# A change to a kernel

A Trainium2 kernel in raw Bass. Each change is traced through the code before it is run; then its result is given, and at the end why.

## The inputs

From the reference program:

~~~python
D_MODEL = 1024
BATCH = 1
SEQ = 1024
DEPTH = 1
D_HEAD = 64
N_HEADS_TOTAL = D_MODEL // D_HEAD
D_MIX = N_HEADS_TOTAL * D_HEAD
N_HEADS_DSA = N_HEADS_TOTAL // 2
N_HEADS_FOX = N_HEADS_TOTAL - N_HEADS_DSA
N_IDX_HEADS = 4
D_IDX = 64
TOP_K_MAX = 256
ROPE_THETA = 500000.0
ROT_DIM = D_HEAD // 4
ROT_DIM_IDX = D_IDX // 4
D_FF = ((8 * D_MODEL // 3 + 255) // 256) * 256
BLOCK_Q_FOX = 128
BLOCK_Q_DSA = 64
N_MOD = 6
RMS_EPS = 1e-6
SPLIT_SIZES = (
    N_HEADS_DSA * D_HEAD,
    N_HEADS_DSA * D_HEAD,
    N_HEADS_DSA * D_HEAD,
    N_IDX_HEADS * D_IDX,
    D_IDX,
    N_IDX_HEADS,
    N_HEADS_FOX * D_HEAD,
    N_HEADS_FOX * D_HEAD,
    N_HEADS_FOX * D_HEAD,
    N_HEADS_FOX,
)
D_IN = int(sum(SPLIT_SIZES))
SPLIT_POINTS = [int(v) for v in np.cumsum(SPLIT_SIZES)[:-1]]
kernel_name = "hymba_dsa_fox_adaln_block"
_drawn_inputs = setup_inputs
def setup_inputs(seed: int = 0) -> dict:
    key = jax.random.key(seed)
    ks = jax.random.split(key, 16)
    f32 = jnp.float32
    nrm = lambda k, shape, s: jax.random.normal(k, shape, f32) * s
    x = jax.random.normal(ks[0], (BATCH, SEQ, D_MODEL), f32)
    c = jax.random.normal(ks[1], (BATCH, D_MODEL), f32)
    offset = jax.random.randint(ks[2], (BATCH, 1), 0, 1024, dtype=jnp.int32)
    positions = (offset + jnp.arange(SEQ, dtype=jnp.int32)[None, :]).astype(jnp.int32)
    return {
        "x": x,
        "c": c,
        "positions": positions,
        "ada_w": nrm(ks[3], (DEPTH, D_MODEL, N_MOD * D_MODEL), 0.5 * D_MODEL ** -0.5),
        "ada_b": nrm(ks[4], (DEPTH, N_MOD * D_MODEL), 0.02),
        "norm_attn_g": 1.0 + nrm(ks[5], (DEPTH, D_MODEL), 0.02),
        "w_in": nrm(ks[6], (DEPTH, D_MODEL, D_IN), D_MODEL ** -0.5),
        "b_forget": 2.0 + nrm(ks[7], (DEPTH, N_HEADS_FOX), 0.5),
        "dsa_norm_g": 1.0 + nrm(ks[8], (DEPTH, N_HEADS_DSA * D_HEAD), 0.02),
        "fox_norm_g": 1.0 + nrm(ks[9], (DEPTH, N_HEADS_FOX * D_HEAD), 0.02),
        "w_out": nrm(ks[10], (DEPTH, D_MIX, D_MODEL), D_MIX ** -0.5),
        "norm_ffn_g": 1.0 + nrm(ks[11], (DEPTH, D_MODEL), 0.02),
        "w_gate": nrm(ks[12], (DEPTH, D_MODEL, D_FF), D_MODEL ** -0.5),
        "w_up": nrm(ks[13], (DEPTH, D_MODEL, D_FF), D_MODEL ** -0.5),
        "w_down": nrm(ks[14], (DEPTH, D_FF, D_MODEL), D_FF ** -0.5),
        "final_norm_g": 1.0 + nrm(ks[15], (D_MODEL,), 0.02),
    }
def setup_inputs(seed=0):
    import zlib
    import numpy as np
    out = dict(_drawn_inputs(seed))
    spreads = {}
    factors = {'norm_attn_g': 4.594,
     'dsa_norm_g': 8.0,
     'fox_norm_g': 8.0,
     'norm_ffn_g': 8.0,
     'final_norm_g': 2.867}
    for name, (base, spread) in spreads.items():
        noise = np.random.default_rng([zlib.crc32(name.encode()), seed]).standard_normal(out[name].shape)
        drawn = base * np.exp(spread * noise) if base else spread * noise
        out[name] = __import__('jax').numpy.asarray(drawn.astype(out[name].dtype))
    for name, factor in factors.items():
        out[name] = (out[name] * factor).astype(out[name].dtype)
    return out
~~~

## The kernel

This version passes the check below. Parts that the changes do not touch are left out, as marked.

~~~python
from contextlib import ExitStack
import numpy as np
import concourse.bass as bass
from concourse import mybir
F32 = mybir.dt.float32
F32R = mybir.dt.float32r
I32 = mybir.dt.int32
ALU = mybir.AluOpType
ACT = mybir.ActivationFunctionType
P = 128
SEQ = 1024
D = 1024
TT = SEQ // P
KT = D // P
DH = 64
NH = 8
IH = 4
ROT = DH // 4
HALF = ROT // 2
TOPK = min(256, SEQ // 4)
# ... lines 21 to 25 left out
BANK = 512
GW = NH * DH
IDXW = IH * DH + DH + IH + NH
COL_IDX = 3 * GW
COL_FOX = COL_IDX + IH * DH + DH + IH
# ... lines 31 to 35 left out
SIGN_TILES = (6, 7)
BISECT = len(EXPONENTS) + MANTISSA
# ... lines 38 to 44 stand in the diff
N_OUT = KT
FIRST_TOPK = TOPK // P
UNITS = 2 * NH * TT
# ... lines 48 to 55 left out
    step, at = 0, first_score + COUNT_TILE
# ... lines 57 to 64 left out
    for ch in range(1, NC):
# ... lines 66 to 76 left out
INV_FREQ = np.float32(THETA) ** (-np.arange(0, ROT, 2, dtype=np.float32) / ROT)
TWO_PI_A = 6.28125
# ... lines 79 to 85 stand in the diff
MOD_SLOT = [n % 2 if n < 4 else (n + 2) % 4 if n < 28 else 2 + n % 2 for n in range(4 * KT)]
MOD_PREV = [max((m for m in range(n) if MOD_SLOT[m] == MOD_SLOT[n]), default=None) for n in range(4 * KT)]
MOD_USES = [MOD_SLOT[:n + 1].count(MOD_SLOT[n]) for n in range(4 * KT)]
MOD_BASE = (0, 0, 2, 2)
V_PARTS = 2
PAIR = 2 * TT
N_PAIR = NH
N_GROUP = TT // 2
PAIR_PRODUCTS = [(g, j) for g in range(N_GROUP) for j in range(2 * g + 2)]
VALUE_PARTS = {(12, 2): 2, (15, 2): 4, (17, 0): 2, (18, 1): 3, (22, 1): 5, (23, 2): 4}
EVAC_AT = {PAIR * p + at: (p, half) for p in range(N_PAIR) for half, at in enumerate((17, 24))}
BACK_AT = {PAIR * p + at: (p, half) for p in range(N_PAIR) for half, at in enumerate((20, 26))}
NORM_AT = {PAIR * p + at: (p, half) for p in range(N_PAIR) for half, at in enumerate((20, 26))}
# ... lines 99 to 117 stand in the diff
N_FORM = len(FORMS)
LEFT = {"1": ((0, 0), (1, 1), 1), "2": ((1, 0), (1, 1), 1), "3": ((0, 0), None, 0), "4": ((1, 1), None, 0),
# ... lines 120 to 141 left out
DOWN = ["5", "1", "3", "2", "4", "7", "6"]
# ... lines 143 to 151 left out
DOWN_SUMS = [m for m in range(N_DOWN) if RIGHT[DOWN[m // PAIRS]][1]]
GA_BASE = 4 * [16] + 2 * [8 * (N_PROJ - PIECES)]
GB_BASE = 4 * [32] + 2 * [8 * KT]
# ... lines 155 to 161 stand in the diff
    return slice(0, BANK) if t < TT // 2 else slice(BANK, D)
DOWN_BY_V = [m for m in DOWN_SUMS if m % PAIRS % 3 == 1]
SEM_USED = 1
COPIED_OUT = {0: (2, 2), 1: (9, 1), 3: (13, 1)}
# ... lines 166 to 180 left out
    for (at, place), n in sorted(VALUE_PARTS.items()):
# ... lines 182 to 187 left out
def pair_cols(p):
    first = GW + p * 2 * DH if p < N_PAIR // 2 else (p - N_PAIR // 2) * 2 * DH
    return slice(first, first + 2 * DH)
def build(nc, x, c, positions, ada_w, ada_b, norm_attn_g, w_in, b_forget, dsa_norm_g, fox_norm_g,
          w_out, norm_ffn_g, w_gate, w_up, w_down, final_norm_g, out):
    x, c, positions, out = x[0], c[0], positions[0], out[0]
# ... lines 194 to 199 stand in the diff
    g2_dram = nc.dram_tensor("g2_scratch", (1, D), F32, kind="Internal").ap()
    gu_dram = nc.dram_tensor("gu_scratch", (len(DOWN), PAIRS, P, BANK), F32, kind="Internal").ap()
    plan = transposes_plan()
    group_no = {g: n for n, g in enumerate(plan)}
    value_at = value_plan()
    with ExitStack() as ctx:
        def sem(name):
            return ctx.enter_context(nc.semaphore(name))
        def alloc(stack, name, shape, dt=F32):
            return stack.enter_context(nc.sbuf_tensor(name, shape, dt))
        def at(kb, name, shape, dt=F32):
            with ExitStack() as s:
                if kb:
                    alloc(s, f"below_{name}", [P, int(kb * 256)])
                return alloc(s, name, shape, dt)
# ... lines 215 to 239 left out
        cosT = at(147, "cosT", [P, TT, HALF])
        sinT = at(147.25, "sinT", [P, TT, HALF])
# ... lines 242 to 247 stand in the diff
        vecs = at(184, "vecs", [6 * KT, P])
        posi = at(184.5, "posi", [TT, P], I32)
# ... lines 250 to 255 left out
        cumT = at(171, "cumT", [NH * TT, 2, P], F32R)
        ixs = at(172, "ixs", [P, 2, TT, 2, DH])
        qti = at(180, "qti", [P, IH, SEQ], F32R)
        kai = at(196, "kai", [P, SEQ], F32R)
        kbi = at(200, "kbi", [P, SEQ], F32R)
        marks_c = at(160, "marks_c", [P, 2, SEQ])
# ... lines 262 to 269 stand in the diff
        pt_a_rest = {0: (1, at(39.5, "PTa0r", [P, P])), 2: (4, at(201.5, "PTa2r", [P, 3 * P]))}
        pt_b = [at(196, "PTb0", [P, 11 * P]), at(148, "PTb1", [P, 15 * P])]
        mod23 = at(84, "mod23", [P, 2, D])
        spread = [at(88, "spread0", [P, TT, REPS, HALF]), at(192, "spread1", [P, TT, REPS, HALF])]
        marks_d = at(96, "marks_d", [P, 2, SEQ])
        adar = at(96, "adar", [P, 2, D])
        adax = at(156, "adax", [P, 2, D])
        CQ = at(104, "CQ", [P, 2, SEQ], F32R)
        CK = at(112, "CK", [P, 2, SEQ], F32R)
        strip = at(120, "strip", [P, SEQ])
        junk = at(124, "junk", [P, BANK])
        nmin = at(126, "nmin", [P, UNITS])
# ... lines 282 to 292 stand in the diff
        yl = at(72, "yl", [P, KT, SEQ], F32R)
        wo = [at(kb, f"wo{k}", [P, 2, D], F32R) for k, kb in enumerate((104, 112, 148, 196, 180, 188, 156, 172))]
        F = [at(120, "F0", [P, KT, BANK]), at(0, "F1", [P, KT, BANK])]
        xn2 = at(136, "xn2", [P, 2, D])
        XH = [at(kb, f"XH{i}", [P, KT // 2, BANK], F32R) for i, kb in enumerate((180, 196, 156))]
        XL = [at(kb, f"XL{i}", [P, KT // 2, BANK], F32R) for i, kb in enumerate((188, 148, 172))]
# ... lines 299 to 318 left out
        PS = ctx.enter_context(nc.psum_tensor("PS", [P, 8, BANK], F32))
        def pt_home(hd, g, j):
            if hd % 2:
                return pt_b[g % 2], 0
            first, rest = pt_a_rest.get(g, (TT, None))
            return (rest, first) if j >= first else (pt_a[g], 0)
        def pt_write(hd, t, j0, j1):
            home, first = pt_home(hd, t // 2, j0)
            at0 = (j0 - first) * 2 * P + (1 - t % 2) * P
            if j1 - j0 == 1:
                return home[:, at0:at0 + P]
            return home[:, at0:at0 + (2 * (j1 - j0) - 1) * P].rearrange("p (j c) -> p j c", c=P)[:, ::2, :]
        def pt_read(hd, g, j):
# ... lines 332 to 337 stand in the diff
        vec_in = sem("vec_in")
        vec_pe = sem("vec_pe")
        vec_ok = sem("vec_ok")
# ... lines 341 to 347 left out
        raw0_in = [sem(f"raw0_in{i}") for i in range(PIECES)]
        raw_in = [sem(f"raw_in{i}") for i in range(2)]
        stage_out = [sem(f"stage_out{i}") for i in range(2)]
# ... lines 351 to 378 left out
        pj_ev = sem("pj_ev")
# ... lines 380 to 385 left out
        sc_pe = sem("sc_pe")
# ... lines 387 to 397 left out
        cum_ev = sem("cum_ev")
        cumT_pe = sem("cumT_pe")
# ... lines 400 to 412 stand in the diff
        lg_done = sem("lg_done")
        ex_done = sem("ex_done")
        tp_pe = sem("tp_pe")
        tp_ev = sem("tp_ev")
# ... lines 417 to 466 left out
        def low_done(engine, m):
# ... lines 468 to 470 left out
            if by_v:
                engine.wait_ge(gb_lo_v, SEM_USED + by_v)
# ... lines 473 to 482 left out
        count = [0, 0]
# ... lines 484 to 491 left out
        def _(sp):
            def load_piece(n):
# ... lines 494 to 497 left out
                held = raw0[:, n, 0:2 * w] if ch == 0 else raw[:, n % 2, 0:2 * w]
                done = raw0_in[n] if ch == 0 else raw_in[n % 2]
                dst = held.rearrange("p (a n) -> p a n", a=2)
                src = w_in[2 * j * P:(2 * j + 2) * P, :].rearrange("(a p) n -> p a n", p=P)
                w0 = IDXW - NH if ch == 0 else GW
                sp.dma_start(dst[:, :, 0:w0], src[:, :, CHUNK_COL[ch]:CHUNK_COL[ch] + w0]).then_inc(done, 16)
                if ch == 0:
                    sp.dma_start(dst[:, :, w0:w], src[:, :, COL_F:COL_F + NH]).then_inc(done, 16)
# ... lines 506 to 509 left out
            def load_vec(row, vec):
                rows = vec.shape[0] // P
                sp.dma_start(vecs[row:row + rows, :], vec.rearrange("(k p) -> k p", p=P)).then_inc(vec_in, 16)
# ... lines 513 to 530 left out
            sp.dma_start(bfor[:], b_forget[0:1, :].to_broadcast([P, NH])).then_inc(bfor_in, 16)
            for n in range(PIECES, 2 * PIECES):
                load_piece(n)
            def load_values(p):
                cols = slice((p % 4) * 2 * DH, (p % 4 + 1) * 2 * DH)
                if p >= 2:
                    sp.wait_ge(pv_pe, N_GROUP * (p - 1))
                for part in range(V_PARTS):
                    tiles = slice(part * TT // V_PARTS, (part + 1) * TT // V_PARTS)
                    src = v_dram[p // 4].rearrange("(t p) n -> p t n", p=P)[:, tiles, cols]
# ... lines 541 to 555 stand in the diff
                    sp.wait_ge(qk_pe, TT * (hd - 1))
# ... lines 557 to 584 stand in the diff
                    sp.dma_start(cum_dram.rearrange("a h (t p) -> (h t) a p", p=P), cumT[:].bitcast(F32)).then_inc(cum_out, 16)
            def load_mod(n):
                i, k = divmod(n, KT)
                if MOD_PREV[n] is not None:
                    sp.wait_ge(md_done, MOD_PREV[n] + 1)
# ... lines 590 to 596 stand in the diff
                k = WO_ORDER[e]
                if k in wo_late:
                    sp.wait_ge(w_ready, N_PROJ + e - 1)
                    sp.wait_ge(qk_pe, (2 * NH - 1) * TT)
                    sp.dma_start(wo_late[k][:], w_out[k * P:(k + 1) * P, :]).then_inc(wo_in[e % 2], 16)
                    return
                if e >= 2:
                    sp.wait_ge(w_ready, N_PROJ + e - 1)
                else:
# ... lines 606 to 628 stand in the diff
                    sp.wait_ge(rope_out, ROPE_OUT)
# ... lines 630 to 632 left out
                while hd >= 5 and n_mod < sum(h * TT + t <= (hd + 1) * TT + 3 for h, t in MOD_AT):
# ... lines 634 to 638 left out
                if hd == 3:
                    sp.wait_ge(md_ms, 2)
# ... lines 641 to 643 left out
                if hd == 9:
                    sp.wait_ge(md_ms, 3)
                    sp.dma_start(mod23[0:1, 0, :], ada_b[5 * D:6 * D].rearrange("(a n) -> a n", a=1)).then_inc(mod_bias_in, 16)
# ... lines 647 to 658 left out
            sp.wait_ge(tp_ev, group_no["M", 3] + 1)
            sp.dma_start(g2_dram, mod23[0:1, 0, :]).then_inc(g2_out, 16)
# ... lines 661 to 671 left out
            def load_down(m):
# ... lines 673 to 679 left out
                sp.wait_ge(gu_out[form], GU_BASE[form] + 16 * (j + 1))
# ... lines 681 to 685 left out
                for e, part in enumerate(RIGHT[form][0:2]):
                    if part:
                        row, col = (2 * j + part[0]) * P, part[1] * BANK
                        sp.dma_start(rawb[m % DOWN_RAW_B][:, e, :],
                                     w_down[row:row + P, col:col + BANK]).then_inc(gb_in[m % DOWN_RAW_B], 16)
# ... lines 691 to 720 left out
            for t in range(TT - 1):
                sp.wait_ge(fin_ok, t + 1)
                sp.wait_ge(fin_half, SEM_USED + t + 1)
                sp.dma_start(out[t * P:(t + 1) * P, :], x1s[t // 4][:, t % 4, :]).then_inc(out_done, 16)
            sp.wait_ge(fin_half, SEM_USED + TT)
# ... lines 726 to 730 left out
        def _(pool):
# ... lines 732 to 735 left out
            pool.memset(sel[:, 0:sel_off(FIRST_TOPK)], 0.0).then_inc(const_st, 1)
# ... lines 737 to 744 left out
            for t in range(FIRST_TOPK):
                o = sel_off(t) + t * P
                pool.tensor_copy(sel[:, o:o + P], causal[:]).then_inc(const_ok, 1)
            def split(n, hi, lo, src, inc=1, rounded=False):
                if not rounded:
# ... lines 750 to 758 stand in the diff
                    pool.wait_ge(raw_in[n % 2], raw_target[n])
                if ch == 1 and n % PIECES == 0:
# ... lines 761 to 763 left out
                    pool.wait_ge(pj_pe, TT * (ch - 1))
# ... lines 765 to 770 stand in the diff
            pool.wait_ge(strip_ok, 1)
            pool.memset(CK[DH:DH + 4].bitcast(F32), -1.0).then_inc(strip_ok, 1)
# ... lines 773 to 808 stand in the diff
                if k < 2:
                    pool.wait_ge(qk_pe, NH * TT)
                elif k in (4, 5):
                    pool.wait_ge(rope_out, ROPE_OUT)
# ... lines 813 to 845 stand in the diff
                return rawf[mat][n][:, kh * KT // 2:(kh + 1) * KT // 2, :]
# ... lines 847 to 850 left out
            def slot_sum(m):
# ... lines 852 to 861 left out
                pool.tensor_tensor(WSf[m % N_SLOT][:], left(i, mat, a), left(i, mat, b),
                                   ALU.add if sign > 0 else ALU.subtract).then_inc(ws_sum, 1)
            def slot_low(m):
# ... lines 865 to 872 left out
                pool.tensor_tensor(lo, WSf[m % N_SLOT][:] if b else left(i, mat, a), hi.bitcast(F32),
                                   ALU.subtract).then_inc(ws_ready, 1)
# ... lines 875 to 879 left out
            def down_sum(m):
                r = rawb[m % DOWN_RAW_B]
                pool.wait_ge(gb_in[m % DOWN_RAW_B], GB_TARGET[m])
                pool.tensor_tensor(r[:, 0, :], r[:, 0, :], r[:, 1, :],
                                   ALU.add if RIGHT[DOWN[m // PAIRS]][2] > 0 else ALU.subtract).then_inc(gb_sum, 1)
            def down_part(m):
# ... lines 886 to 888 left out
                pool.tensor_tensor(b[:, 1, :], rawb[m % DOWN_RAW_B][:, 0, :], b[:, 0, :].bitcast(F32),
                                   ALU.subtract).then_inc(gb_lo, 1)
# ... lines 891 to 904 left out
        def _(act):
            act.wait_ge(vec_ok, 1)
# ... lines 907 to 952 left out
            def evac_tile(ch, t):
                q = TT * ch + t
                act.wait_ge(pj_pe, q + 1)
                if ch == 0:
                    act.mul(idxn[:, t, 0:IH * DH], PS[:, q % 4, 0:IH * DH], SOFT)
                    act.copy(idxn[:, t, IH * DH:IDXW], PS[:, q % 4, IH * DH:IDXW]).then_inc(pj_ev, 1)
# ... lines 959 to 966 stand in the diff
                    act.wait_ge(ix_pe, g + 1)
                    cols = slice(half * BANK, (half + 1) * BANK)
                    dst = kai[:, cols] if m == 0 else qti[:, m - 1, cols]
                    act.copy(dst, PS[:, 4 + g % 4, :]).then_inc(ix_ev, 1)
            def relu_scores(t, half):
                n = P * (t + 1)
                for h in range(half * IH // 2, (half + 1) * IH // 2):
                    si = IH * (t - FIRST_TOPK) + h
                    act.wait_ge(sc_pe, si + 1)
# ... lines 976 to 991 left out
            def forget():
                act.wait_ge(cum_pe, 1)
                act.copy(cumq[:], PS[:, 4, 0:NH * TT]).then_inc(cum_ev, 1)
                act.wait_ge(cumT_pe, 1)
                act.copy(cumT[:, 0, :], PS[0:NH * TT, 5, 0:P]).then_inc(cumT_ok, 1)
                act.wait_ge(cumT_ok, 2)
# ... lines 998 to 1022 left out
            def evac_group(g):
                n = group_no[g]
                act.wait_ge(tp_pe, n + 1)
                src = PS[:, 4 + n % 2, :]
                if g[0] == "C":
# ... lines 1028 to 1034 stand in the diff
                    i = g[1]
                    if i < 4:
                        act.copy((g1b[:], mod23[:, 0, :])[i // 2][:, (i % 2) * BANK:(i % 2 + 1) * BANK], src).then_inc(tp_ev, 1)
                    else:
                        part = slice(4 * (i - 4), 4 * (i - 3))
                        act.copy(modc[:, part], src[:, 0:4]).then_inc(tp_ev, 1)
                else:
# ... lines 1042 to 1044 left out
                    first, w = halves(P * (t + 1))[b]
                    if hd % 2 == 0:
                        held = N_GROUP * (p - 1) + e + 1
                    else:
                        held = N_GROUP * p + e - 1 if e >= 2 else N_GROUP * (p - 1) + e + 3
                    if held > 0:
                        act.wait_ge(pv_pe, held)
                    j0, j1 = first // P, (first + w) // P
                    if hd % 2 == 0 and t == 1:
                        act.copy(pt_write(hd, t, 0, 1), src[:, 0:P])
                        act.copy(pt_write(hd, t, 1, 2), src[:, P:2 * P]).then_inc(tp_ev, 1)
                    elif j1 - j0 == 1:
                        act.copy(pt_write(hd, t, j0, j1), src[:, 0:w]).then_inc(tp_ev, 1)
                    else:
                        act.copy(pt_write(hd, t, j0, j1), src[:, 0:w].rearrange("p (j c) -> p j c", c=P)).then_inc(tp_ev, 1)
# ... lines 1060 to 1068 left out
            def roots(kind):
                act.wait_ge(ysum, TT if kind else 3 * TT + 1)
                act.activation(stat[:, 3, kind * TT:(kind + 1) * TT], stat[:, 2, kind * TT:(kind + 1) * TT], ACT.Sqrt,
                               bias=epsc[:], scale=1.0 / GW).then_inc(yroot, 1)
# ... lines 1073 to 1077 left out
            for s in range(LAST_STEP):
# ... lines 1079 to 1090 left out
                if s == UNITS + 1:
                    act.wait_ge(w_ready, N_PROJ + N_OUT - len(wo_late))
# ... lines 1093 to 1123 left out
            def slot_high(m):
                i, mat, form = SEQ_FF[m]
                a, b, sign = LEFT[form]
                if b:
                    act.wait_ge(ws_sum, SUMS.index(m) + 1)
# ... lines 1129 to 1150 left out
            def copies(m):
                i, mat, form = SEQ_FF[m]
                C = (Cg, Cu)[mat]
# ... lines 1154 to 1169 left out
                else:
                    act.wait_ge(gs_ok, len(GU_ORDER) * i)
                    if form in ("2", "4"):
                        stored = "4" if form == "2" else "3"
                        act.wait_ge(gu_out[stored], GU_BASE[stored] + 16 * i)
                if form == "2":
                    act.copy(C["21"][:], src).then_inc(done, 1)
                    act.mul(C["22"][:], src, -1.0).then_inc(done, 1)
                else:
                    act.copy(C["11" if form == "4" else "12"][:], src).then_inc(done, 1)
# ... lines 1180 to 1260 left out
        def _(dve):
# ... lines 1262 to 1404 left out
            def count(t, op, limit):
                if n_tk >= 2:
                    dve.wait_ge(tk_st, n_tk - 1)
                did(dve.tensor_scalar(marks[0][:, n_tk % 2, 0:P * (t + 1)], view(t), limit, 0.0, op, ALU.add,
                                      accum_out=col(0, t)))
# ... lines 1410 to 1643 left out
            def halves_of(t):
                half, tt = divmod(t, TT // 2)
                rows, cols = slice(t * P, (t + 1) * P), slice(tt * P, (tt + 1) * P)
# ... lines 1647 to 1700 left out
            def combine(m):
                i, mat, form = SEQ_FF[m]
                C = (Cg, Cu)[mat]
# ... lines 1704 to 1796 left out
            def down_evac(p, tt):
# ... lines 1798 to 1801 left out
                if p in COPIED_OUT:
                    first, step = COPIED_OUT[p]
# ... lines 1804 to 1862 left out
        def _(pe):
# ... lines 1864 to 1889 left out
            def tile(ch, t, part=None, rows_of=None):
# ... lines 1891 to 1896 left out
                if q >= 4 and rows_of.start == 0:
                    pe.wait_ge(pj_ev, q - 3)
                for k in rows_of:
# ... lines 1900 to 1905 left out
                    if ch in TURNED:
                        f, half = divmod(t, 2)
                        cols = slice((k % 2) * w + f * P, (k % 2) * w + (f + 1) * P)
                        rows = slice(half * BANK, (half + 1) * BANK)
# ... lines 1910 to 1913 left out
                    rows = slice(t * P, (t + 1) * P)
# ... lines 1915 to 1944 left out
            def index_scores(t, half):
                n = P * (t + 1)
                for h in range(half * IH // 2, (half + 1) * IH // 2):
                    si = IH * (t - FIRST_TOPK) + h
                    if si < 2:
                        pe.wait_ge(ix_ev, 2 * (IH + 1))
# ... lines 1951 to 1954 left out
                    for b, w in halves(n):
                        dst = PS[:, 4 + 2 * (si % 2) + b // BANK, 0:w]
                        pe.matmul(dst, q, kai[:, b:b + w], start=True, stop=False)
                        last = pe.matmul(dst, q, kbi[:, b:b + w], start=False, stop=True)
                    last.then_inc(sc_pe, 1)
            def cumulative():
                pe.wait_ge(sc_done, IH * (TT - FIRST_TOPK))
# ... lines 1962 to 1966 left out
                pe.transpose(PS[0:NH * TT, 5, 0:P], cumq[:], ident[:]).then_inc(cumT_pe, 1)
# ... lines 1968 to 1983 left out
            def turn(g):
                n = group_no[g]
                if n >= 2:
                    pe.wait_ge(tp_ev, n - 1)
                dst = PS[:, 4 + n % 2, :]
                if g[0] == "M":
                    i = g[1]
                    pe.wait_ge(md_done, MOD_NEEDS[i])
                    if i < 4:
                        src = (g1b[:], mod23[:, 0, :])[i // 2][:, (i % 2) * BANK:(i % 2 + 1) * BANK]
                        pe.matmul(dst, ones[:], src, start=True, stop=True).then_inc(tp_pe, 1)
# ... lines 1995 to 2000 left out
                if g[0] == "C":
                    i, half = divmod(g[1], 2)
                    pe.wait_ge(spread_ok, SPREAD_OK + i + 1)
                    srcs = [spread[i][:, 4 * half + e, :, :].rearrange("p a d -> p (a d)") for e in range(4)]
                else:
                    u, b = g[1], g[2]
                    pe.wait_ge(ex_done, u + 1)
                    first, w = halves(P * (u % TT + 1))[b]
                    srcs = [LP[:, u % 3, first + i * P:first + (i + 1) * P] for i in range(w // P)]
                for i, src in enumerate(srcs):
                    last = pe.transpose(dst[:, i * P:(i + 1) * P], src, ident[:])
                last.then_inc(tp_pe, 1)
# ... lines 2013 to 2028 stand in the diff
                    pe.matmul(dst, q, KA[i][:, b:b + w], start=True, stop=False)
                    if hd < NH:
                        last = pe.matmul(dst, CQ[0:DH + 4, hd % 2, t * P:(t + 1) * P], CK[0:DH + 4, hd % 2, b:b + w],
# ... lines 2032 to 2034 left out
                last.then_inc(qk_pe, 1)
# ... lines 2036 to 2040 left out
            def values(s, place):
                p, products = value_at.get((s, place), (0, []))
                for g, j in products:
                    t = 2 * g + 1
                    if j == 0:
                        pe.wait_ge(tp_ev, group_no["T", PAIR * p + TT + t, len(halves(P * (t + 1))) - 1] + 1)
                        if g == 0:
                            pe.wait_ge(qkv_in[p % 2], 16 * V_PARTS * (p // 2 + 1))
# ... lines 2049 to 2051 left out
                    for a in range(2):
                        rows = slice(a * DH, (a + 1) * DH)
# ... lines 2054 to 2057 left out
            def turn_y(g):
# ... lines 2059 to 2062 left out
                elif g < Y_EARLY + 2:
                    pe.wait_ge(tp_ev, len(plan))
# ... lines 2065 to 2071 left out
            pe.wait_ge(cumT_ok, 2)
# ... lines 2073 to 2093 left out
            def out_part(q, ks, first, last):
                rows = slice(q // 2 * P, (q // 2 + 1) * P)
                cols = slice(q % 2 * BANK, (q % 2 + 1) * BANK)
                for k in ks:
                    if q == 0:
                        pe.wait_ge(w_ready, N_PROJ + WO_ORDER.index(k) + 1)
# ... lines 2100 to 2145 left out
            def right(form):
                first, second = slice(0, BANK), slice(BANK, SEQ)
                upper, lower = slice(0, KT // 2), slice(KT // 2, KT)
                if form in ("2", "4", "3", "5"):
                    cols = first if form in ("2", "4") else second
                    rows = upper if form in ("2", "3") else lower
# ... lines 2152 to 2161 left out
            for m, (i, mat, form) in enumerate(SEQ_FF):
# ... lines 2163 to 2170 left out
                if i == 0 and form in ("1", "6", "7"):
                    pe.wait_ge(x_lo, ("1", "6", "7").index(form) + 1)
# ... lines 2173 to 2182 left out
                if m in (4, 5):
                    product(m, slice(BANK - P, BANK)).then_inc(pr_pe, 1)
# ... lines 2185 to 2190 left out
            def down(m, tt, first, stop):
                a, b = AS[m % DOWN_SLOTS], BS[m % DOWN_SLOTS]
                rows = slice(tt * P, (tt + 1) * P)
# ... lines 2194 to 2240 left out
~~~

## The check

Each version is built for the chip and then run in the instruction-level simulator with its race detector on. The run must end, and the outputs must be finite and agree with the reference within bounds. A version can fail by a data race, a semaphore race, a deadlock, NaN or inf, wrong values, a read of memory that it has not written, or a refusal by the build. The simulator fills memory that was never written with NaN and refuses most reads of bytes that still belong to an earlier tile.

## Change 1, to the kernel above

~~~diff
--- before.py
+++ after.py
@@ -38,7 +38,7 @@
 SCORE_TILES = (0, 1, 2, 3, 5, 6)
 COUNT_TILE = 8
 SOFT = DH ** -0.5
-CHUNK_COL = [COL_IDX, COL_FOX, COL_FOX + GW, COL_FOX + 2 * GW, 0, GW, 2 * GW]
+CHUNK_COL = [COL_IDX, COL_FOX + 2 * GW, COL_FOX, COL_FOX + GW, 0, GW, 2 * GW]
 NC = len(CHUNK_COL)
 PIECES = 4
 N_PROJ = NC * PIECES
@@ -79,7 +79,7 @@
 TWO_PI_B = float(np.float32(round((2 * np.pi - 6.28125) * 2 ** 20) / 2 ** 20))
 TWO_PI_C = float(2 * np.pi - 6.28125 - round((2 * np.pi - 6.28125) * 2 ** 20) / 2 ** 20)
 ROPE_STEPS = 19
-CHOICE_TILES = ((), (1, 2, 6, 7), (1, 2, 6, 7))
+CHOICE_TILES = ((6, 7), (1, 3, 5, 6, 7), (1, 3, 5, 6, 7), (1, 4, 6, 7))
 CHOICE_LATE = {TT * hd + t: 1 for hd, tiles in enumerate(CHOICE_TILES) for t in tiles}
 MOD_TILES = {hd: (6, 7) if hd < 6 else (1, 2, 6, 7) for hd in (*range(4, 12), 13)}
 MOD_AT = [(hd, t) for hd, tiles in MOD_TILES.items() for t in tiles]
@@ -99,19 +99,19 @@
 LAST_STEP = PAIR * (N_PAIR - 1) + 28
 Y_EARLY = 2
 WO_ORDER = [0, 1, 4, 5, 6, 7, 3, 2]
-WO_HEAD = {0: 12, 1: 12, 4: 13, 5: 13, 6: 14, 7: 14}
 WO_LAST = (0, 1)
 Y_GROUPS = [(k, half) for ks in (range(KT // 2, KT), range(KT // 2)) for half in range(2) for k in ks]
 CHOICE_OPS = 8
-CHOICE_EARLY = 5 * CHOICE_OPS
+CHOICE_EARLY = 4 * CHOICE_OPS
 MOD_UNITS = [9 * TT + 3, 9 * TT + 4, 12 * TT + 4, 12 * TT + 5, 13 * TT + 4, 13 * TT + 5, 14 * TT + 5, 14 * TT + 6]
 MOD_GROUP = (4, 5, 0, 1, 6, 7, 2, 3)
 MOD_NEEDS = {0: 8, 1: 8, 2: 32, 3: 32, 4: 16, 5: 16, 6: 24, 7: 24}
-TURNED = (1, 2, 4, 5)
-VALUES = (3, 6)
-QK_BASE = {1: 0, 2: 1, 4: 2, 5: 3}
+TURNED = (2, 3, 4, 5)
+VALUES = (1, 6)
+QK_BASE = {2: 0, 3: 1, 4: 2, 5: 3}
+LOW_AHEAD = ((0, 1), (2,), (3,), (4,))
+QK_SCALE = {2: -SOFT, 3: 1.0, 4: -SOFT, 5: 1.0}
 ANGLE_UNITS = [TT + 5, TT + 6, 2 * TT + 5, 2 * TT + 6]
-ROPE_HEADS = (4, 5, 6)
 REPS = P // HALF
 PAIRS = FT // 2
 FORMS = ["2", "4", "3", "5", "1", "6", "7"]
@@ -155,7 +155,11 @@
 GB_TARGET = []
 for _m in range(N_DOWN):
     GB_TARGET.append((GB_TARGET[_m - DOWN_RAW_B] if _m >= DOWN_RAW_B else GB_BASE[_m]) + (32 if _m in DOWN_SUMS else 16))
-GU_BASE = dict(zip(DOWN, 2 * [8 * (NC - 1) * TT] + [16 * MOD_SLOT.count(0), 16 * MOD_SLOT.count(1)] + 2 * [64 * V_PARTS] + [16]))
+GU_BASE = dict(zip(DOWN, 2 * [8 * TT * (NC - 1 + len(TURNED))] + [16 * MOD_SLOT.count(0), 16 * MOD_SLOT.count(1)] + 2 * [64 * V_PARTS] + [16]))
+def stores_through(ch):
+    return 8 * TT * sum(2 if c in TURNED else 1 for c in range(1, ch + 1))
+def stores_ahead(n):
+    return sum(32 if 1 + m // TT in TURNED else 16 for m in range(n % 2, n, 2))
 def done_first(t):
     return slice(BANK, D) if t < TT // 2 else slice(0, BANK)
 def done_last(t):
@@ -194,6 +198,7 @@
     ada_w, ada_b, w_in, w_out = ada_w[0], ada_b[0], w_in[0], w_out[0]
     w_gate, w_up, w_down = w_gate[0], w_up[0], w_down[0]
     qk_dram = nc.dram_tensor("qk_scratch", (len(TURNED), GW, SEQ), F32, kind="Internal").ap()
+    qk_low_dram = nc.dram_tensor("qk_low_scratch", (len(TURNED), GW, SEQ), F32, kind="Internal").ap()
     v_dram = nc.dram_tensor("v_scratch", (len(VALUES), SEQ, GW), F32, kind="Internal").ap()
     cum_dram = nc.dram_tensor("cum_scratch", (2, NH, SEQ), F32, kind="Internal").ap()
     x1_dram = nc.dram_tensor("x1_scratch", (SEQ, D), F32, kind="Internal").ap()
@@ -242,6 +247,8 @@
         cumq = at(147.5, "cumq", [P, NH * TT])
         raw = at(148, "raw", [P, 2, D])
         stage = at(156, "stage", [P, 2, BANK])
+        stage_h = at(172, "stageh", [P, 2, BANK], F32R)
+        stage_l = at(176, "stagel", [P, 2, BANK], F32R)
         acc1 = at(160, "acc1", [P, 2 * D])
         ada1 = at(0, "ada1", [P, KT, 2 * D])
         raw0 = at(168, "raw0", [P, PIECES, D])
@@ -262,8 +269,8 @@
         rot = at(196, "rot", [P, 4, TT * (IH + 1) * HALF])
         O = at(0, "O", [P, TT, D])
         g1b = at(32, "g1b", [P, D])
-        QT = [at(kb, f"QT{i}", [P, SEQ], F32R) for i, kb in enumerate((180, 40, 52))]
-        KA = [at(kb, f"KA{i}", [P, SEQ], F32R) for i, kb in enumerate((184, 44, 56))]
+        QT = [at(kb, f"QT{i}", [P, SEQ], F32R) for i, kb in enumerate((180, 40, 52, 172))]
+        KA = [at(kb, f"KA{i}", [P, SEQ], F32R) for i, kb in enumerate((184, 44, 56, 176))]
         KB = [at(kb, f"KB{i}", [P, SEQ], F32R) for i, kb in enumerate((188, 48, 60))]
         LP = at(64, "LP", [P, 3, SEQ])
         pt_a = [at(203, "PTa0", [P, 2 * P]), at(36, "PTa1", [P, 7 * P]), at(92, "PTa2", [P, 8 * P]), at(76, "PTa3", [P, 15 * P])]
@@ -282,11 +289,11 @@
         sums = at(126.5, "sums", [P, UNITS])
         rinv = at(127, "rinv", [P, UNITS])
         modc = at(127.5, "modc", [P, 2 * KT])
-        Qd = at(172, "Qd", [P, SEQ])
-        Kd = at(176, "Kd", [P, SEQ])
         turnF = [at(156, "turnF0", [P, SEQ]), at(160, "turnF1", [P, SEQ])]
         RX = [at(180, "RX0", [P, SEQ]), at(184, "RX1", [P, SEQ])]
         RT = [at(188, "RT0", [P, SEQ]), at(192, "RT1", [P, SEQ])]
+        RL = [at(180, "RL0", [P, SEQ], F32R), at(184, "RL1", [P, SEQ], F32R)]
+        RH = [at(188, "RH0", [P, SEQ], F32R), at(192, "RH1", [P, SEQ], F32R)]
         Vn = [at(164, "Vn0", [P, TT, 2 * DH]), at(168, "Vn1", [P, TT, 2 * DH])]
         wo_late = {3: at(120, "wolate3", [P, D]), 2: at(52, "wolate2", [P, D])}
         yh = at(40, "yh", [P, KT, SEQ], F32R)
@@ -332,6 +339,8 @@
             home, first = pt_home(hd, g, j)
             at0 = (j - first) * 2 * P
             return home[:, at0:at0 + (2 * P if j <= 2 * g else P)]
+        def qk_home(hd):
+            return 0 if hd == 0 else 3 if hd == 1 else 2 - hd % 2
         def mod_weights(n):
             slot = MOD_SLOT[n]
             return (adar, adax)[slot // 2][:, slot % 2, :]
@@ -400,13 +409,10 @@
         cumT_ok = sem("cumT_ok")
         rope_d = sem("rope_d")
         rx_in, rope_out, spread_ok = vec_in, bfor_in, mod1_pe
-        RX_IN, ROPE_OUT, SPREAD_OK = 16 * 6 + 32, 16 + 32, 2
+        RX_IN, ROPE_OUT, SPREAD_OK = 16 * 6 + 64, 16 + 64, 2
         qk_in = [sem(f"qk_in{i}") for i in range(2)]
-        qk_hi = sem("qk_hi")
-        k_lo = sem("k_lo")
-        q_lo = sem("q_lo")
+        pj_lo = sem("pj_lo")
         strip_ok = sem("strip_ok")
-        cq_ready = vec_ok
         md_ms = sem("md_ms")
         md_done = sem("md_done")
         qk_pe = sem("qk_pe")
@@ -541,15 +547,22 @@
                     sp.dma_start(Vn[p % 2][:, tiles, :], src).then_inc(qkv_in[p % 2], 16)
             def load_qk(hd):
                 b, first, row = hd % 2, 0 if hd < NH else 2, hd % NH * DH
-                if hd >= 1:
-                    sp.wait_ge(k_lo, hd)
-                    sp.wait_ge(q_lo, hd)
-                for i, dst in enumerate((Qd, Kd)):
-                    for half in range(2):
-                        sp.dma_start(dst[half * DH:(half + 1) * DH, :],
-                                     qk_dram[first + i, row:row + DH, :]).then_inc(qk_in[b], 16)
-            def rope_rows(i):
-                rows = qk_dram[2:4].rearrange("c (h d) s -> (c h) d s", d=DH)
+                i = qk_home(hd)
+                if hd >= 2:
+                    sp.wait_ge(qk_pe, TT * (hd - 1))
+                q_high, q_low, k_high, k_low = (dram[first + e, row:row + DH, :] for e in range(2) for dram in (qk_dram, qk_low_dram))
+                sp.dma_start(QT[i][0:DH, :].bitcast(F32), q_high).then_inc(qk_in[b], 16)
+                sp.dma_start(KA[i][0:DH, :].bitcast(F32), k_high).then_inc(qk_in[b], 16)
+                sp.dma_start(QT[i][DH:P, :].bitcast(F32), q_low).then_inc(qk_in[b], 16)
+                sp.dma_start(KA[i][DH:P, :].bitcast(F32), k_high).then_inc(qk_in[b], 16)
+                if hd < NH:
+                    sp.dma_start(CQ[0:DH, b, :].bitcast(F32), q_high).then_inc(qk_in[b], 16)
+                    sp.dma_start(CK[0:DH, b, :].bitcast(F32), k_low).then_inc(qk_in[b], 16)
+                else:
+                    sp.dma_start(KB[i][0:DH, :].bitcast(F32), k_low).then_inc(qk_in[b], 16)
+                    sp.dma_start(KB[i][DH:P, :].bitcast(F32), k_low).then_inc(qk_in[b], 16)
+            def rope_rows(dram, i):
+                rows = dram[2:4].rearrange("c (h d) s -> (c h) d s", d=DH)
                 return rows[:, i * HALF:(i + 1) * HALF, :]
             def load_cum(hd):
                 if hd >= 2:
@@ -557,28 +570,33 @@
                 sp.dma_start(CK[DH:DH + 2, hd % 2, :].bitcast(F32), cum_dram[:, hd, :]).then_inc(ckb_in[hd % 2], 16)
                 sp.dma_start(CQ[DH + 2:DH + 4, hd % 2, :].bitcast(F32), cum_dram[:, hd, :]).then_inc(ckb_in[hd % 2], 16)
             for ch in range(1, NC):
-                if ch == 5:
-                    for i in range(2):
-                        sp.wait_ge(stage_out[i], 16 * 3 * TT // 2)
-                    sp.wait_ge(sc_pe, IH * (TT - FIRST_TOPK))
-                    load_qk(0)
                 if ch == 6:
                     sp.wait_ge(strip_ok, 4)
                     sp.wait_ge(cum_out, 16)
                     load_cum(0)
                     load_cum(1)
+                    for i in range(2):
+                        sp.wait_ge(stage_out[i], stores_through(3))
+                    sp.wait_ge(sc_pe, IH * (TT - FIRST_TOPK))
+                    load_qk(0)
                 for t in range(TT):
                     q = TT * (ch - 1) + t
                     sp.wait_ge(pj_ev, TT * ch + t + 1)
                     if ch in TURNED:
+                        sp.wait_ge(pj_lo, TT * (ch - TURNED[0]) + t + 1)
+                    if ch in TURNED:
                         f, half = divmod(t, 2)
-                        dst = qk_dram[QK_BASE[ch], f * P:(f + 1) * P, half * BANK:(half + 1) * BANK]
+                        for dram, held in ((qk_dram, stage_h), (qk_low_dram, stage_l)):
+                            sp.dma_start(dram[QK_BASE[ch], f * P:(f + 1) * P, half * BANK:(half + 1) * BANK],
+                                         held[:, q % 2, :].bitcast(F32)).then_inc(stage_out[q % 2], 16)
                     else:
-                        dst = v_dram[VALUES.index(ch), t * P:(t + 1) * P, :]
-                    sp.dma_start(dst, stage[:, q % 2, :]).then_inc(stage_out[q % 2], 16)
+                        sp.dma_start(v_dram[VALUES.index(ch), t * P:(t + 1) * P, :], stage[:, q % 2, :]
+                                     ).then_inc(stage_out[q % 2], 16)
                     if t < PIECES and ch + 1 < NC:
                         load_piece(PIECES * (ch + 1) + t)
-                    if ch == 6 and t == 4:
+                    if ch == 6 and t == 2:
+                        for i in range(2):
+                            sp.wait_ge(stage_out[i], stores_through(5))
                         load_qk(1)
                 if ch == 4:
                     sp.wait_ge(cumT_ok, 2)
@@ -590,7 +608,7 @@
                 elif n == 0:
                     sp.wait_ge(tk_done, TT - FIRST_TOPK)
                 elif MOD_SLOT[n] == 2:
-                    sp.wait_ge(rope_d, 4)
+                    sp.wait_ge(rope_d, 6)
                 sp.dma_start(mod_weights(n), ada_w[k * P:(k + 1) * P, (2 + i) * D:(3 + i) * D]
                              ).then_inc(mod_in[MOD_SLOT[n]], 16)
             def load_out(e):
@@ -606,23 +624,26 @@
                     sp.wait_ge(md_done, max(n for n in range(4 * KT) if MOD_SLOT[n] == e) + 1)
                 sp.dma_start(adar[:, e % 2, :], w_out[k * P:(k + 1) * P, :]).then_inc(wo_in[e % 2], 16)
             for i in range(2):
-                sp.wait_ge(stage_out[i], 16 * (NC - 1) * TT // 2)
+                sp.wait_ge(stage_out[i], stores_through(NC - 1))
             sp.wait_ge(pj_pe, NC * TT)
             sp.wait_ge(marks_free, 1)
             load_values(0)
             load_values(1)
             n_mod = 0
             for hd in range(2 * NH - 2):
-                if hd == 1:
+                if hd == 3:
                     sp.wait_ge(qk_pe, TT)
+                    sp.wait_ge(tp_ev, group_no["C", 3] + 1)
                     for i in range(2):
-                        sp.dma_start(RX[i][:], rope_rows(i)).then_inc(rx_in, 16)
+                        sp.dma_start(RX[i][:], rope_rows(qk_dram, i)).then_inc(rx_in, 16)
+                        sp.dma_start(RT[i][:], rope_rows(qk_low_dram, i)).then_inc(rx_in, 16)
                 if 1 <= hd and hd + 1 < NH:
                     load_cum(hd + 1)
                 if hd + 2 == NH:
-                    sp.wait_ge(rope_d, 6)
+                    sp.wait_ge(rope_d, 12)
                     for i in range(2):
-                        sp.dma_start(rope_rows(i), RX[i][:]).then_inc(rope_out, 16)
+                        sp.dma_start(rope_rows(qk_dram, i), RH[i][:].bitcast(F32)).then_inc(rope_out, 16)
+                        sp.dma_start(rope_rows(qk_low_dram, i), RL[i][:].bitcast(F32)).then_inc(rope_out, 16)
                     load_mod(n_mod)
                     load_mod(n_mod + 1)
                     n_mod += 2
@@ -750,9 +771,17 @@
                     pool.tensor_copy(hi, src).then_inc(w_hi, inc)
                 pool.wait_ge(w_hi, n + 1)
                 return pool.tensor_tensor(lo, src, hi.bitcast(F32), ALU.subtract)
+            def low_tile(ch, t):
+                n = TT * (ch - 1) + t
+                pool.wait_ge(pj_ev, TT * ch + t + 1)
+                pool.tensor_tensor(stage_l[:, n % 2, :], stage[:, n % 2, :], stage_h[:, n % 2, :].bitcast(F32),
+                                   ALU.subtract).then_inc(pj_lo, 1)
             for n in range(N_PROJ):
                 ch = n // PIECES
                 w = IDXW if ch == 0 else GW
+                if ch - 1 in TURNED:
+                    for t in LOW_AHEAD[n % PIECES]:
+                        low_tile(ch - 1, t)
                 if ch == 0:
                     pool.wait_ge(raw0_in[n], 32)
                 else:
@@ -765,6 +794,9 @@
                 hi, lo = wsl(n)
                 held = raw0[:, n, 0:2 * w] if ch == 0 else raw[:, n % 2, 0:2 * w]
                 split(n, hi[:, 0:2 * w], lo[:, 0:2 * w], held, rounded=ch == 0).then_inc(w_ready, 1)
+                if ch - 1 in TURNED and n % PIECES == PIECES - 1:
+                    for t in range(LOW_AHEAD[-1][-1] + 1, TT):
+                        low_tile(ch - 1, t)
             pool.wait_ge(pj_pe, (NC - 1) * TT)
             pool.wait_ge(w_ready, N_PROJ)
             pool.memset(CQ[DH:DH + 4].bitcast(F32), 1.0).then_inc(strip_ok, 1)
@@ -773,36 +805,26 @@
             pool.wait_ge(strip_ok, 2)
             pool.memset(strip[:, 0:SEQ - P], 0.0).then_inc(strip_ok, 1)
             pool.tensor_copy(strip[:, SEQ - P:], causal[:]).then_inc(strip_ok, 1)
-            def prepare(hd):
-                b, i = hd % 2, 0 if hd == 0 else 2 - hd % 2
-                pool.wait_ge(qk_in[b], 64 * (hd // 2 + 1))
-                if hd >= 2:
-                    pool.wait_ge(qk_pe, TT * (hd - 1))
-                pool.tensor_copy(QT[i][:], Qd[:]).then_inc(qk_hi, 1)
-                pool.tensor_copy(KA[i][:], Kd[:]).then_inc(qk_hi, 1)
-                if hd < NH:
-                    pool.tensor_copy(CQ[0:DH, b, :], Qd[0:DH, :]).then_inc(cq_ready, 1)
-                pool.wait_ge(qk_hi, 2 * hd + 2)
-                low, rows = (CK[0:DH, b, :], slice(0, DH)) if hd < NH else (KB[i][:], slice(0, P))
-                pool.tensor_tensor(low, Kd[rows, :], KA[i][rows, :].bitcast(F32), ALU.subtract).then_inc(k_lo, 1)
-                pool.wait_ge(k_lo, hd + 1)
-                pool.tensor_tensor(QT[i][DH:P, :], Qd[DH:P, :], QT[i][DH:P, :].bitcast(F32), ALU.subtract).then_inc(q_lo, 1)
-                pool.wait_ge(q_lo, hd + 1)
-            def rotate(part):
+            def rotate():
                 cos, sin = turnF
-                if part == 0:
-                    pool.wait_ge(rx_in, RX_IN)
-                    pool.wait_ge(tp_ev, group_no["C", 3] + 1)
-                    for i in range(2):
-                        pool.tensor_tensor(RT[i][:], RX[i][:], sin[:], ALU.mult).then_inc(rope_d, 1)
-                elif part == 1:
-                    pool.wait_ge(rope_d, 2)
-                    for i in range(2):
-                        pool.tensor_tensor(RX[i][:], RX[i][:], cos[:], ALU.mult).then_inc(rope_d, 1)
-                else:
-                    pool.wait_ge(rope_d, 4)
-                    pool.tensor_tensor(RX[0][:], RX[0][:], RT[1][:], ALU.subtract).then_inc(rope_d, 1)
-                    pool.tensor_tensor(RX[1][:], RX[1][:], RT[0][:], ALU.add).then_inc(rope_d, 1)
+                pool.wait_ge(rx_in, RX_IN)
+                for i in range(2):
+                    pool.tensor_tensor(RX[i][:], RX[i][:], RT[i][:], ALU.add).then_inc(rope_d, 1)
+                pool.wait_ge(rope_d, 2)
+                for i in range(2):
+                    pool.tensor_tensor(RT[i][:], RX[i][:], sin[:], ALU.mult).then_inc(rope_d, 1)
+                pool.wait_ge(rope_d, 4)
+                for i in range(2):
+                    pool.tensor_tensor(RX[i][:], RX[i][:], cos[:], ALU.mult).then_inc(rope_d, 1)
+                pool.wait_ge(rope_d, 6)
+                pool.tensor_tensor(RX[0][:], RX[0][:], RT[1][:], ALU.subtract).then_inc(rope_d, 1)
+                pool.tensor_tensor(RX[1][:], RX[1][:], RT[0][:], ALU.add).then_inc(rope_d, 1)
+                pool.wait_ge(rope_d, 8)
+                for i in range(2):
+                    pool.tensor_copy(RH[i][:], RX[i][:]).then_inc(rope_d, 1)
+                pool.wait_ge(rope_d, 10)
+                for i in range(2):
+                    pool.tensor_tensor(RL[i][:], RX[i][:], RH[i][:].bitcast(F32), ALU.subtract).then_inc(rope_d, 1)
             def split_out(k):
                 e = WO_ORDER.index(k)
                 pool.wait_ge(wo_in[e % 2], 16 * (e // 2 + 1))
@@ -813,33 +835,21 @@
                 elif k == 6:
                     pool.wait_ge(md_done, 4 * KT)
                 elif k == 7:
-                    pool.wait_ge(k_lo, 2 * NH)
-                    pool.wait_ge(q_lo, 2 * NH)
+                    pool.wait_ge(qk_pe, 2 * TT)
                 else:
                     pool.wait_ge(pv_pe, N_PAIR * N_GROUP - (k == 3))
                 src = wo_late[k][:] if k in wo_late else adar[:, e % 2, :]
                 split(N_PROJ + e, wo[k][:, 0, :], wo[k][:, 1, :], src).then_inc(w_ready, 1)
-            pool.wait_ge(cumT_ok, 2)
-            prepare(0)
             pool.wait_ge(pj_pe, NC * TT)
-            prepare(1)
             for i, angle in enumerate((cosT, sinT)):
                 pool.tensor_copy(spread[i][:], angle[:].unsqueeze(2).to_broadcast([P, TT, REPS, HALF])).then_inc(spread_ok, 1)
-            for hd in range(2 * NH):
-                if 1 <= hd and hd + 1 < 2 * NH:
-                    prepare(hd + 1)
-                    if hd + 1 in ROPE_HEADS:
-                        rotate(ROPE_HEADS.index(hd + 1))
-                    if hd == 3:
-                        for dst in (g1b, mod23):
-                            pool.memset(dst[:], 0.0).then_inc(md_ms, 1)
-                    if hd == 9:
-                        pool.wait_ge(tp_ev, group_no["M", 5] + 1)
-                        pool.memset(mod23[:, 0, :], 0.0).then_inc(md_ms, 1)
-                for k in WO_ORDER:
-                    if WO_HEAD.get(k) == hd:
-                        split_out(k)
-            for k in WO_ORDER[-len(wo_late):]:
+            pool.wait_ge(tp_ev, group_no["C", 3] + 1)
+            for dst in (g1b, mod23):
+                pool.memset(dst[:], 0.0).then_inc(md_ms, 1)
+            rotate()
+            pool.wait_ge(tp_ev, group_no["M", 5] + 1)
+            pool.memset(mod23[:, 0, :], 0.0).then_inc(md_ms, 1)
+            for k in WO_ORDER:
                 split_out(k)
             def left(i, mat, quadrant):
                 n, kh = quadrant
@@ -959,8 +969,11 @@
                     return
                 n = q - TT
                 if n >= 2:
-                    act.wait_ge(stage_out[n % 2], 16 * (n // 2))
-                act.mul(stage[:, n % 2, :], PS[:, q % 4, :], -SOFT if ch in (1, 4) else 1.0).then_inc(pj_ev, 1)
+                    act.wait_ge(stage_out[n % 2], stores_ahead(n))
+                act.mul(stage[:, n % 2, :], PS[:, q % 4, :], QK_SCALE.get(ch, 1.0))
+                if ch in TURNED:
+                    act.mul(stage_h[:, n % 2, :], PS[:, q % 4, :], QK_SCALE[ch])
+                act.sem_inc(pj_ev, 1)
             def evac_item(m):
                 for half in range(2):
                     g = 2 * m + half
@@ -1028,7 +1041,7 @@
                     i, half = divmod(g[1], 2)
                     if g[1] == 0:
                         for e in range(2):
-                            act.wait_ge(stage_out[e], 16 * (NC - 1) * TT // 2)
+                            act.wait_ge(stage_out[e], stores_through(NC - 1))
                         act.wait_ge(marks_free, 1)
                     act.copy(turnF[i][:, half * BANK:(half + 1) * BANK], src).then_inc(tp_ev, 1)
                 elif g[0] == "M":
@@ -2013,16 +2026,14 @@
             def logits(u):
                 hd, t = divmod(u, TT)
                 if t == 0:
-                    pe.wait_ge(k_lo, hd + 1)
-                    pe.wait_ge(q_lo, hd + 1)
+                    pe.wait_ge(qk_in[hd % 2], 96 * (hd // 2 + 1))
                     if hd < NH:
                         pe.wait_ge(ckb_in[hd % 2], 32 * (hd // 2 + 1))
-                        pe.wait_ge(cq_ready, SEM_USED + hd + 1)
                 if u >= 2:
                     pe.wait_ge(lg_done, u - 1)
                 else:
                     pe.wait_ge(pj_ev, NC * TT - 2 * (1 - u))
-                i = 0 if hd == 0 else 2 - hd % 2
+                i = qk_home(hd)
                 q = QT[i][:, t * P:(t + 1) * P]
                 for b, w in halves(P * (t + 1)):
                     dst = PS[:, 2 * (u % 2) + b // BANK, 0:w]
~~~

### Trace

1. Hunks in diff order:
 - `CHUNK_COL` puts the fox values in chunk 1 and the fox queries and keys in 2 and 3.
 - `CHOICE_TILES` and `CHOICE_EARLY` move top-k work; `WO_HEAD` and `ROPE_HEADS` go.
 - `TURNED`, `VALUES`, `QK_BASE` follow the new chunk order; `LOW_AHEAD` and `QK_SCALE` are new.
 - `GU_BASE`, `stores_through` and `stores_ahead` recount `stage_out`.
 - `qk_low_dram`, `stage_h` (172), `stage_l` (176), `QT[3]`, `KA[3]`, `RL`, `RH` are new; `Qd` and `Kd` go.
 - `pj_lo` replaces `qk_hi`, `k_lo`, `q_lo`, `cq_ready`.
 - SP stores high and low parts; `load_qk` fills the matmul operands directly.
 - Pool gains `low_tile`, loses `prepare`, and runs `rotate`, the memsets and `split_out` in a straight line.
 - `evac_tile` on ACT writes `stage` and `stage_h`, then calls `act.sem_inc(pj_ev, 1)`.
 - `logits` waits on `qk_in` instead of the low-part semaphores.

2. Choice counts. Before: 8 late tiles and 40 early operations, 48 in all. After: 2+5+5+4 = 16 late and 32 early, again 48. The last late unit is 31, ahead of unit 64, the first of the DSA heads. This closes.

3. Chunk mapping. `VALUES` (1, 6) gives fox values as `v_dram[0]` and DSA values as `v_dram[1]`, which match `p // 4`. Chunks 2 and 3 become `qk_dram[0:2]` with scales `-SOFT` and 1, and chunks 4 and 5 become `qk_dram[2:4]`. `pair_cols` and `load_qk` agree with that.

4. `stage_out` counts. Chunk 1 adds 64 per parity and chunks 2 to 5 add 128 each. `stores_through(3)` = 64 × 5 = 320, `stores_through(5)` = 576, and `stores_through(6)` = 640. For n = 40, `stores_ahead` sums even m below 40: 64 + 512 = 576. Could chunk 6 increments meet the 576 wait at `t == 2`? The chunk 6 evacuation of each parity first waits for 576, so no later store of that parity can be issued before all the earlier ones have landed. The count is sound.

5. Can `low_tile` deadlock? For chunk 3, n = 12 runs low tiles 0 and 1 of chunk 2. SP stores tile 0 after `pj_lo` 1, then loads piece 12; tile 1 then gives piece 13. At n = 14 low tile 3 comes before the split, while piece 14 is loaded after the store of tile 2. At n = 15 low tile 4 needs the store of tile 2, which SP can do. Tiles 5 to 7 follow the last split. The printed lines show no cycle.

6. `load_qk`. Heads 0 to 7 issue six DMAs: four for QT and KA, two for CQ and CK. Heads 8 to 15 issue four plus two for KB. Each gives 96, matching `96 * (hd // 2 + 1)`. Reuse for head 2 waits for `qk_pe` 8, after head 0; head 15 waits for 112, after head 13. Homes run 0, 3, 2, 1, 2, 1. Head 1 lands on 172 to 180 after the stores of chunk 5 have finished reading `stage_h` and `stage_l`. `QT[0]` and `KA[0]` over `qti` wait for all of `sc_pe`. The operand rows remain high against high, low against high, and high or low against `k_low`.

7. Neighbours of `stage_h` and `stage_l`. `ixs` spans 172 to 180, the same bytes. The lines that place the index items relative to chunk 2 are left out, so no fault can be drawn there. `raw0` covers 168 to 184 but is read in chunk 0 only.

8. `rotate`. `rope_d` rises 2, 4, 6, 8, 10, 12, with a wait between dependent groups. RX is loaded after `qk_pe` 8 and after group C3, so `spread1` at 192 is no longer read. `RH` over `RT` waits for 8; `RL` over `RX` is elementwise in place after 10. The four loads and four stores match `RX_IN` = 96+64 and `ROPE_OUT` = 16+64. `mod_weights` slots 2 and 3 cover the cosine and sine tiles, last read by `rope_d` 6. The `mod23` memset follows C3, and the reads of `spread0` at 88 end before that.

9. `split_out` order. k = 4, 5 wait for `rope_out`; k = 7 at 172 waits for `qk_pe` 16, after head 1's use of `QT[3]` and `KA[3]`; k = 6 waits for all of `md_done`. `md_ms` 2 is issued before `rotate`, so SP at `hd == 3` can advance. This closes too.

10. `pj_ev`. The old line attached `.then_inc(pj_ev, 1)` to the ACT multiply. Now neither `act.mul(stage[:, n % 2, :], ...)` nor `act.mul(stage_h[:, n % 2, :], ...)` carries an increment, and `act.sem_inc(pj_ev, 1)` stands alone. Does it fire after the multiplies finish? The Trainium skill's PSUM page classes semaphore operations as sequencer-only: the sequencer waits only for dispatch of earlier engine instructions, and a standalone increment is not a completion signal unless it sits on a drain. No drain or self-wait is printed here.

11. Following n = 0 (chunk 1, q = 8): ACT dispatches the 512-element copy from PSUM bank 0 to `stage` slot 0, then `pj_ev` becomes 9. SP waits for `TT * ch + t + 1` = 9 and starts the DMA from `stage[:, 0, :]` with the write still unordered. PE at q = 12 waits for `pj_ev` ≥ 9 and writes bank 0 again, which that wait does not order with the ACT read. In chunk 2, n = 8, `pj_ev` 17 releases `low_tile`, which reads both `stage` and `stage_h` on Pool. `pj_lo` only orders the SP stores after Pool's subtraction. The last trip, n = 47, has the same form. ACT's FIFO order does nothing for these readers on other engines.

12. Weighing. The counts, buffer reuse and head rotation hold on the printed lines. The detached increment leaves every stage write without a completion edge to its reader, from chunk 1 on and on every schedule, and a race detector should meet it before any values are compared. The remaining doubts are the hidden placement of the `ixs` reads and whether the builder gives `sem_inc` completion semantics. The forecast is a data race on `stage` or on the PSUM bank under it.

Verdict before the run: it fails with a data race (chance of passing: 24 in 100).

### Result

The version failed with a semaphore race.

~~~text
SemaphoreRace: Activation (I-2793) increments semaphore 162:pj_ev from 8 to 9 and is not ordered after DVE (I-5613)'s wait for it >= 8, which can be met by Activation (I-2781) (incremented it to 6), Activation (I-2787) (incremented it to 7), Activation (I-2790) (incremented it to 8) and also by Activation (I-2781) (incremented it to 6), Activation (I-2787) (incremented it to 7) and this update: on hardware the wait may pass after either.
~~~

## Trying a fix

Step 10 found it. I-2793 fits the standalone `act.sem_inc(pj_ev, 1)` of chunk 1's first tile, raising the count from 8 to 9. It may overtake I-2790's completion increment, so DVE's wait for 8 can pass early. Each increment must sit on the tile's last multiply.

~~~diff
--- before.py
+++ after.py
@@ -971,8 +971,8 @@
                 if n >= 2:
                     act.wait_ge(stage_out[n % 2], stores_ahead(n))
-                act.mul(stage[:, n % 2, :], PS[:, q % 4, :], QK_SCALE.get(ch, 1.0))
+                last = act.mul(stage[:, n % 2, :], PS[:, q % 4, :], QK_SCALE.get(ch, 1.0))
                 if ch in TURNED:
-                    act.mul(stage_h[:, n % 2, :], PS[:, q % 4, :], QK_SCALE[ch])
-                act.sem_inc(pj_ev, 1)
+                    last = act.mul(stage_h[:, n % 2, :], PS[:, q % 4, :], QK_SCALE[ch])
+                last.then_inc(pj_ev, 1)
             def evac_item(m):
                 for half in range(2):
~~~

Each tile still adds one to `pj_ev`, now when its last multiply completes, so the increments follow ACT's order and cover both writes and the PSUM reads. Chunk 0 already puts one increment on the second of two ACT writes. No count or buffer changes. The risk is a fault hidden so far: `stage_h` and `stage_l` over `ixs`, or the long straight-line order on Pool. The printed waits for those look sound, so a pass is more likely. Chance of passing: 77 in 100.

The patched version failed with a data race.

~~~text
RaceCondition: Serialization hazard (Pool instruction with Q7 core 4 writing SBUF partitions 64-79 then Pool instruction with Q7 core 0 writing SBUF partitions 64-79): the earlier instruction is Pool instruction #99 and engine Pool is only synchronized with Pool instructions through #97 when the current instruction issues; two Q7 cores both reading, or both writing, the same 16 SBUF partitions at the same time can corrupt data and hang the Pool engine (seen on trn2 hardware). Make the Pool engine wait for the earlier instruction's completion before it issues the current one.
Earlier instruction:
I-1548 :  PL TensorTensor wait:S[pj_ev]>=48 out=[dt.float32r@stagel_set+512:[[1024, 128], [1, 512]]] in=[dt.float32@stage_set+512:[[1024, 128], [1, 512]], dt.float32@stageh_set+512:[[1024, 128], [1, 512]]] op=AluOpType.subtract  update:S[pj_lo]++1
Current instruction:
[cut]
~~~

### A second try, on top of the first

The first fault is gone; a second one that it hid now shows. The current instruction is cut. The earlier one is `low_tile(5, 7)`: `TT * ch + t + 1` is 48, and n = 39 uses slot 1. The next printed Pool instruction, `pool.memset(CQ[DH:DH + 4]...)`, starts at partition 64, so its core 0 works where the full-height subtraction used core 4. The change puts low tiles 5 to 7 after the last split, so `w_ready` no longer covers Pool's latest work. Tile 7's wait for 48 reaches only tile 5 (#97), through ACT's wait for that slot's stores; #98 and #99 stay open. The memset needs Pool to wait for all 8 × 4 = 32 `pj_lo` increments. Later partial-height memsets keep their `strip_ok` waits.

~~~diff
--- before.py
+++ after.py
@@ -800,4 +800,5 @@
             pool.wait_ge(pj_pe, (NC - 1) * TT)
             pool.wait_ge(w_ready, N_PROJ)
+            pool.wait_ge(pj_lo, TT * len(TURNED))
             pool.memset(CQ[DH:DH + 4].bitcast(F32), 1.0).then_inc(strip_ok, 1)
             pool.wait_ge(strip_ok, 1)
~~~

`low_tile` alone raises `pj_lo`, on Pool, and its 32nd increment belongs to the instruction named in the message. The wait therefore covers both open subtractions and cannot deadlock, since they are issued before it. The printed Pool work after the strip covers all partitions, so its core mapping stays fixed. What remains is a later fault in the rotation, head reuse or left-out lines; a pass is still more likely. Chance of passing: 76 in 100.

The patched version passed the check.

The run shows both reports gone; the patched version was not run on a chip. The first patch cures the first fault: each increment again fires on an engine completion. The new wait cures the second fault by giving the CQ memset the completion it lacked. It gives up the overlap of the last subtractions with that memset. Two phrases need correcting: the first forecast's "printed waits for those look sound", since no wait ahead of that memset covered the last two low tiles, and "Later partial-height memsets", since only the CK memset is one in the printed lines.

## Why change 1 failed

The PSUM rule of step 10 decides the first fault. It applies to the counter too: a sequencer increment can overtake a completion increment of the same semaphore. Before the change each evacuation raised `pj_ev` on completion, in ACT's queue order. A chip could be harmed too (not run): DVE's wait, which stands in left-out lines, could pass before chunk 0's last copy has finished, and the waits of SP, Pool and PE before later evacuations finish.

The second rule is on the Trainium skill's GPSIMD page: a Q7 core starts the next Pool instruction once its own share is done. Cores are counted from the operand's start partition, so a change of start partition can put two cores on the same 16 partitions; where both write them, or both read them, a completion wait or an explicit drain has to stand between the two instructions. Before the change the splits were the last Pool work printed ahead of the memsets, and the `w_ready` wait covered them.

The trace in hindsight. Step 10 named the right line, and step 12 forecast the wrong first failure from it. Step 11 says "then `pj_ev` becomes 9", which assumes that all eight chunk 0 increments had already landed. Putting chunk 0's `act.copy(...).then_inc(pj_ev, 1)` beside `act.sem_inc(pj_ev, 1)`, with `pe.wait_ge(pj_ev, q - 3)` = 5 at q = 8, would have raised the question that step 12 left out: which waits at lower counts can the new increment meet?

The unordered data accesses of step 11 follow from the same line but were not reported. The patched version does not have them, since `last` completes after the earlier multiply on ACT.

The trace missed the second fault. Step 5 says "Tiles 5 to 7 follow the last split" and checks that order for deadlock alone. Reading on to the memset at partition `DH`, and asking which wait covers those tiles, would have shown the gap.

To carry over. When a change moves an increment off an engine instruction onto a standalone semaphore operation, check the count as well as the data: if other increments of that semaphore fire on completion, and the new one is ordered neither after them nor after the wait that counts them, it can overtake them and meet that wait. When it appends Pool work after the instruction that a later wait covers, check the next Pool instruction that starts at another partition.
